# A change to a kernel

A Trainium2 kernel in raw Bass. Each change is traced through the code before it is run; then its result is given, and at the end why.

## The inputs

From the reference program:

~~~python
D_MODEL = 1024
BATCH = 1
SEQ = 512
DEPTH = 2
DEC_BATCH = 8
DEC_SEQ = 1
PAST_LEN = 4096
PAGE_SIZE = 128
N_HEADS = 8
N_KV = 2
HPG = N_HEADS // N_KV
HEAD_DIM = 64
CMP_BLOCK = 32
CMP_STRIDE = 16
CMP_HIDDEN = 64
SEL_BLOCK = 64
N_SEL = 16
WINDOW = 512
QBLOCK = 64
D_A = D_MODEL // 4
CONV_A = 3
D_C = D_MODEL // 4
CONV_C = 31
N_BUCKETS = 32
MAX_DIST = 128
N_MEM = 256
X_HEADS = 4
X_HEAD_DIM = 128
D_FF = -(-8 * D_MODEL // (3 * 256)) * 256
Q_W = N_HEADS * HEAD_DIM
KV_W = 6 * N_KV * HEAD_DIM
NG_W = 3 * N_HEADS
A_W = 3 * D_A
C_W = 2 * D_C
MG_W = 3 * D_MODEL
P_IN = Q_W + KV_W + NG_W + A_W + C_W + MG_W
SPLITS = (Q_W, Q_W + KV_W, Q_W + KV_W + NG_W, Q_W + KV_W + NG_W + A_W, Q_W + KV_W + NG_W + A_W + C_W)
NEG_INF = -1e30
SEL_FORCE = 1e6
SEL_NEG = -1e9
RMS_EPS = 1e-6
LN_EPS = 1e-5
kernel_name = 'hybrid_nsa_shortconv_conformer_decoder_step'
~~~

The reference program's inputs, by name, type and shape:

~~~text
x_prompt: float32 [1, 512, 1024]
x_sample: float32 [8, 1, 1024]
mem_prompt: float32 [1, 256, 1024]
cache_kv: float32 [2, 320, 128, 4, 2, 64]
page_table: int32 [8, 32]
cache_win: float32 [2, 8, 512, 2, 2, 64]
state_conv_a: float32 [2, 8, 2, 256]
state_conv_c: float32 [2, 8, 30, 256]
cache_mem: float32 [2, 8, 256, 2, 4, 128]
rel_bias: float32 [32, 8]
norm_g: float32 [2, 6, 1024]
mem_norm_g: float32 [2, 1024]
w_in: float32 [2, 1024, 5656]
conv_a_w: float32 [2, 3, 256]
conv_c_w: float32 [2, 31, 256]
conv_c_b: float32 [2, 256]
conv_c_ln_g: float32 [2, 256]
conv_c_ln_b: float32 [2, 256]
cmp_w1: float32 [2, 2, 2048, 64]
cmp_b1: float32 [2, 2, 64]
cmp_w2: float32 [2, 2, 64, 64]
cmp_b2: float32 [2, 2, 64]
cmp_pe: float32 [2, 2, 32, 64]
w_nsa_out: float32 [2, 512, 1024]
w_a_out: float32 [2, 256, 1024]
w_c_out: float32 [2, 256, 1024]
w_o: float32 [2, 1024, 1024]
w_xq: float32 [2, 1024, 512]
w_xkv: float32 [2, 1024, 1024]
w_xo: float32 [2, 512, 1024]
w_ffn_in: float32 [2, 1024, 5632]
w_ffn_out: float32 [2, 2816, 1024]
~~~

## The kernel

This version passes the check below. Parts that the changes do not touch are left out, as marked.

~~~python
from contextlib import ExitStack, contextmanager
import numpy as np
import concourse.bass as bass
from concourse import mybir
F32 = mybir.dt.float32
F32R = mybir.dt.float32r
I32 = mybir.dt.int32
U32 = mybir.dt.uint32
ALU = mybir.AluOpType
ACT = mybir.ActivationFunctionType
AX = mybir.AxisListType
P = 128
D_MODEL = 1024
KC = D_MODEL // P
SEQ = 512
NB = 8
TOK = SEQ + NB
HALF = TOK // 2
# ... lines 19 to 23 left out
N_HEADS, N_KV, HD = 8, 2, 64
HPG = N_HEADS // N_KV
# ... lines 26 to 43 left out
U_MIX, U_MG, U_OUT, U_WO, U_XKV, U_XQ, U_XO, U_FI, U_FO, U_END = 0, 20, 44, 52, 60, 68, 72, 80, 124, 148
RING = 4
SLOTS = 4
GATES = U_OUT - U_MG
EARLY = 16
# ... lines 49 to 60 left out
def shape_constants():
# ... lines 62 to 67 left out
    rows = np.concatenate([
# ... lines 69 to 90 left out
def build(nc, A, O):
# ... lines 92 to 94 left out
    def sem(name):
        s = owner[-1].enter_context(nc.semaphore(name))
        sems.append(s)
        return s
# ... lines 99 to 107 left out
                def _(e):
                    e.dma_reset()
                    for s in sems[first:]:
                        e.sem_clear(s)
# ... lines 112 to 118 left out
    with stack:
        xT = sb(stack, "xT", [P, KC, TOK])
        act_hi_at = (nc.sbuf_base + 31) // 32 * 32
        act_hi = sb(stack, "act_hi", [P, KC, TOK], F32R)
        act_lo_at = (nc.sbuf_base + 31) // 32 * 32
# ... lines 124 to 129 stand in the diff
        w_lo = sb(stack, "w_lo", [P, 2, KC * P], F32R)
        ident = sb(stack, "ident", [P, P])
# ... lines 132 to 143 left out
        pg = stack.enter_context(nc.psum_tensor("pg", [P, 2, 2, 512], F32))
        pn = stack.enter_context(nc.psum_tensor("pn", [P, 2, 512], F32))
        pa = [stack.enter_context(nc.psum_tensor(f"pa{i}", [P, 512], F32)) for i in range(2)]
# ... lines 147 to 151 left out
        raw_full = [sem(f"raw_full{i}") for i in range(RING)]
        whi_ready, w_ready = sem("whi_ready"), sem("w_ready")
# ... lines 154 to 162 left out
        def unit_parts(v):
# ... lines 164 to 177 left out
            if u < U_WO:
                col = slice(P * (u - U_OUT), P * (u - U_OUT) + P)
# ... lines 180 to 199 left out
        def copies(v):
            u = v % U_END
            return 2 if u < 4 else 4 if U_OUT <= u < U_WO else 1
        def landed(v):
            return 16 * sum(copies(x) for x in range(v % RING, v + 1, RING))
        def tile_of(v):
            L, u = divmod(v, U_END)
            assert not U_MG <= u < U_OUT
            u = u if u < U_FO else U_FO + (u - U_FO) // 3
# ... lines 209 to 215 stand in the diff
            for v in range(lo, min(hi, V_ALL)):
                if v >= RING:
                    if is_split(v - RING):
                        e.wait_ge(w_ready, split_at[v - RING] + 1)
                    else:
                        e.wait_ge(unit_done, v - RING + 1)
                for dst, src in unit_parts(v):
                    e.dma_start(dst, src).then_inc(raw_full[v % RING], 16)
        def split_hi(e, v):
            if v >= V_ALL or not is_split(v):
                return
            n = split_at[v]
            e.wait_ge(raw_full[v % RING], landed(v))
            if n >= 2:
                e.wait_ge(unit_done, SPLIT[n - 2] + 1)
            dst, src = w_hi[:, n % 2, :], w_raw[:, v % RING, :]
            (e.copy(dst, src) if e is nc.scalar else e.tensor_copy(dst, src)).then_inc(whi_ready, 1)
        def split_lo(e, v):
            if v >= V_ALL or not is_split(v):
                return
            n = split_at[v]
            e.wait_ge(whi_ready, n + 1)
            e.tensor_tensor(w_lo[:, n % 2, :], w_raw[:, v % RING, :], w_hi[:, n % 2, :].bitcast(F32), ALU.subtract).then_inc(w_ready, 1)
        def whole(e, v):
            e.wait_ge(raw_full[v % RING], landed(v))
# ... lines 241 to 248 left out
        def unit_pe(e, v, operand, k0=0, kn=KC, first=True, last=True, widths=(HALF, HALF), chunk=None):
            if is_split(v):
                s = split_at[v]
                e.wait_ge(w_ready, s + 1)
# ... lines 253 to 271 left out
        class Norm:
# ... lines 273 to 278 left out
            def gain(self, c):
                at = V_GAIN + KC * self.k + c
                return vecs_all[:, self.L, at:at + 1]
            def square_of(self, c):
                return self.sq[:, 0 if c == 0 else 1 + (c - 1) % (SLOTS - 1), :]
            def act_square(self, e, c, src):
# ... lines 285 to 289 left out
                dst = self.square_of(c)
                e.activation(halves(dst) if len(src.shape) == 3 else dst, src, ACT.Square).then_inc(sq_ready, 1)
# ... lines 292 to 318 left out
            def dve_scaled(self, e, c, src):
# ... lines 320 to 324 left out
                e.scalar_tensor_tensor(self.t[:, n % SLOTS, :], src, self.gain(c), self.bc, ALU.mult, ALU.mult).then_inc(t_ready, 1)
            def end_post(self, e, c):
                n = KC * self.i + c
                e.wait_ge(t_ready, n + 1)
                e.tensor_tensor(xT[:, c, :], xT[:, c, :], self.t[:, n % SLOTS, :], ALU.add).then_inc(ended[n % 2], 1)
# ... lines 330 to 332 left out
            def act_high(self, e, c):
                e.activation(act_hi[:, c, :], xT[:, c, :], ACT.Copy, scale=self.gain(c)).then_inc(hi_ready, 1)
            def dve_low(self, e, c):
                e.wait_ge(hi_ready, KC * self.i + c + 1)
                e.scalar_tensor_tensor(act_lo[:, c, :], xT[:, c, :], self.gain(c), act_hi[:, c, :].bitcast(F32), ALU.mult, ALU.subtract).then_inc(lo_ready, 1)
# ... lines 338 to 376 left out
        def convert_hi(e, n, dst, src, scale=1.0):
            e.activation(dst, src, ACT.Copy, scale=scale).then_inc(op_hi, 1)
        def convert_lo(e, n, dst, src, high, scale=1.0):
            e.wait_ge(op_hi, n + 1)
            e.scalar_tensor_tensor(dst, src, scale, high.bitcast(F32), ALU.mult, ALU.subtract).then_inc(op_lo, 1)
        def mix_stage(block, L, S):
# ... lines 383 to 387 left out
            w1l, w2l, w2z, ng_l, ng_h, ng_r, ng_mm, ng_th, ng_sc = S["mix_sems"]
# ... lines 389 to 409 left out
            def _(e):
                if L == 0:
                    for c in range(1, KC - 1):
                        N.pool_acc(e, c)
                    N.pool_rstd(e)
                else:
                    e.wait_ge(unit_done, v0)
                e.memset(w2[:], 0.0).then_inc(w2z, 1)
            @block.scalar
            def _(e):
                if L == 0:
                    split_hi(e, 0)
                    split_hi(e, 1)
                    for c in range(KC):
                        N.act_high(e, c)
                        N.act_square(e, c, xT[:, c, :])
                for u in range(1, U_MG):
                    split_hi(e, v0 + u + 1)
                e.wait_ge(ng_l, 16)
                e.copy(ng_hi[:], ng_raw[:]).then_inc(ng_h, 1)
                e.wait_ge(ng_sc, 1)
                e.activation(th[:], th[:], ACT.Tanh, scale=0.5).then_inc(ng_th, 1)
# ... lines 432 to 456 left out
            def _(e):
                for u in range(U_MG):
                    unit_pe(e, v0 + u, (act_hi, act_lo), chunk=N.low_chunk if u == 0 else late_tail(N) if u == 1 else None)
                    if u == 1:
                        N.pe_spread(e)
                e.wait_ge(ng_r, 1)
                for k in range(KC):
                    wk = slice(k * P, (k + 1) * P)
                    for n, (w, x) in enumerate(((ng_lo, act_hi), (ng_hi, act_lo), (ng_hi, act_hi))):
                        for h in range(2):
                            mm = e.matmul(pa[h][:, 0:HALF], w[:, wk], x[:, k, h * HALF:(h + 1) * HALF],
                                          start=k == 0 and n == 0, stop=k == KC - 1 and n == 2)
                mm.then_inc(ng_mm, 1)
# ... lines 470 to 480 left out
        def layer_buffers(L):
            S = {"b4": ExitStack(), "b3": ExitStack(), "b2": ExitStack(), "mix_sems": mix_sems[L],
# ... lines 483 to 498 left out
        with phase_semaphores(), ExitStack() as scope:
# ... lines 500 to 524 left out
            with nc.Block() as block:
                @block.sync
                def _(e):
# ... lines 528 to 530 left out
                    for dst, src in ((ident[:], C["ident"]), (rows_oh[:], C["rows"]), (line1h[:], C["line"]), (grp[:], C["grp"]),
                                     (ov[:], C["ov"]), (iota[:], C["iota"]), (jrow[:], C["jrow"]), (flip[:], C["flip"])):
                        e.dma_start(dst, src.ap()).then_inc(ld, 16)
# ... lines 534 to 560 left out
                def _(e):
                    e.memset(minus_half[:], -0.5).then_inc(fill, 1)
                    e.wait_ge(fill, 1)
                    e.wait_ge(m_sqs, 3)
                    e.tensor_tensor(m_rstd[:], m_ms[:], minus_half[:, 0:2], ALU.pow).then_inc(m_pow, 1)
                @block.scalar
                def _(e):
                    e.wait_ge(ldx, 48)
                    for t in range(2):
                        if t:
                            e.wait_ge(m_sqs, 1)
                        e.activation(m_sq[:], m_nat[:, t, :], ACT.Square, accum_out=m_ms[:, t:t + 1]).then_inc(m_sqs, 1)
                @block.vector
                def _(e):
# ... lines 575 to 598 left out
                    for t in range(5):
                        w = P if t < 4 else NB
                        for q in range(2):
                            e.wait_ge(tr_done, n + 1)
                            src = pa[n % 2][:].rearrange("p (c w) -> p c w", c=4)[:, :, 0:w]
                            e.tensor_copy(xT[:, 4 * q:4 * q + 4, P * t:P * t + w], src).then_inc(tr_used, 1)
# ... lines 605 to 650 left out
        S = layer_buffers(0)
        with nc.Block() as block:
            mix_stage(block, 0, S)
        for L in range(DEPTH):
          with phase_semaphores():
            S["cm_in"] = sem("cm_in")
            S["ffn_sems"] = sem("th_f"), sem("hf"), sem("lo_f"), sem("t1_f"), sem("t2_f")
            pem, cbs = sem("pem"), sem("cbs")
            vecs = vecs_all[:, L]
            w1l, w2l = S["mix_sems"][0:2]
            z, oac, u_c, us_c, w1, w2, b2row, cbias, gateT, k_new, nat_new, q_blk = (S[n] for n in (
                "z", "oac", "u_c", "us_c", "w1", "w2", "b2row", "cbias", "gateT", "k_new", "nat_new", "q_blk"))
            Z_K, Z_A, Z_C = 4, 10, 16
            upto_b2 = S["b2"]
            nat = sb(upto_b2, f"nat{L}", [P, 5, KV_W])
            ends = sb(upto_b2, f"ends{L}", [38, 2, 2 * P])
            gate_n = sb(upto_b2, f"gate_n{L}", [P, QT, NG_W])
            with ExitStack() as scope:
# ... lines 669 to 677 left out
                with nc.Block() as block:
                    @block.sync
                    def _(e):
# ... lines 681 to 690 left out
                        e.dma_start(o_layer("kv_prompt").rearrange("o i (t p) k g d -> p (o i t) (k g d)", p=P), nat[:, 0:4, 0:512]).then_inc(outs, 16)
                        e.dma_start(o_layer("win_prompt").rearrange("o i (t p) k g d -> p (o i t) (k g d)", p=P), nat[:, 0:4, 512:768]).then_inc(outs, 16)
                        e.dma_start(o_layer("kv_sample").rearrange("o b i k g d -> (o b i) (k g d)"), nat[0:NB, 4, 0:512]).then_inc(outs, 16)
                        e.dma_start(o_layer("win_sample")[:, :, WINDOW - 1:WINDOW].rearrange("o b w k g d -> (o b w) (k g d)"), nat[0:NB, 4, 512:768]).then_inc(outs, 16)
# ... lines 695 to 733 left out
                    def _(e):
                        e.activation(th[:], z[:, Z_C + 2:Z_C + 4, :], ACT.Tanh, scale=0.5).then_inc(tanh_c, 1)
                        n = 0
                        for t in range(5):
                            w = P if t < 4 else NB
                            for q in range(2):
                                e.wait_ge(nt_done, n + 1)
                                mm = e.copy(nat[0:w, t, 512 * q:512 + 256 * q], pa[n % 2][0:w, 0:512 - 256 * q])
                                if q == 1 and t < 4:
                                    mm = e.copy(gate_n[:, t, :], pa[n % 2][:, 256:256 + NG_W])
                                mm.then_inc(nt_used, 1)
# ... lines 745 to 752 stand in the diff
                            mm = e.copy(cb[:, i:i + 1], src)
                        mm.then_inc(cbs, 1)
                    @block.vector
                    def _(e):
# ... lines 757 to 759 left out
                        e.tensor_tensor(u_a[:, :, CA - 1:], z[:, Z_A + 4:Z_A + 6, :], z[:, Z_A:Z_A + 2, :], ALU.mult).then_inc(ua_ready, 1)
                        e.wait_ge(tanh_c, 1)
                        e.scalar_tensor_tensor(u_c[:, :, CC - 1:], th[:], 1.0, z[:, Z_C:Z_C + 2, :], ALU.add, ALU.mult).then_inc(uc_ready, 1)
# ... lines 763 to 802 left out
            NCH = SEQ // STRIDE
            with phase_semaphores(), ExitStack() as outer:
              with ExitStack() as scope:
                ck = sb(outer, "ck", [P, NCH])
                cv = sb(outer, "cv", [NCH, P])
# ... lines 808 to 815 left out
                N0 = S["norm0"]
                def side_by_side(e, kv):
                    for q in range(2):
                        for g in range(2):
# ... lines 820 to 825 stand in the diff
                        for tt in range(5):
                            w, at_ = (P, tt * P) if tt < 4 else (NB, SEQ)
                            cut = ident[:] if tt < 4 else ident[:, P - NB:P]
                            mm = e.matmul(N0.bc[:, at_:at_ + w], N0.r[:, tt:tt + 1].broadcast_to([P, P]), cut, start=True, stop=True)
                        mm.then_inc(rn_bc, 1)
                        e.wait_ge(pr_used, 8)
                        for kv in range(2):
                            for i in range(8):
                                mm = e.matmul(pg[:, 0, 0, kv * 64:(kv + 1) * 64], w1[:, kv, i, :], pairs[:, i, 2 * kv:2 * kv + 2, :],
                                              start=i == 0, stop=i == 7)
                        mm.then_inc(comp, 1)
                        e.wait_ge(hid, 1)
                        e.matmul(pa[0][:, 0:NCH], w2[:, 0, :], pairs[:, 0, 0, :], start=True, stop=True)
                        e.matmul(pa[1][0:NCH, 0:P], pairs[:, 0, 1, :], w2[:, 1, :], start=True, stop=True).then_inc(cmp2, 1)
# ... lines 840 to 845 stand in the diff
                            e.copy(second[g * 64:(g + 1) * 64, :, 0:NCH], src[64:128, :, g, :]).then_inc(half2, 1)
                        e.wait_ge(pre, 1)
                        e.activation(thp[:], first[:, :, 0:NCH], ACT.Tanh, scale=0.5).then_inc(thd, 1)
                        e.wait_ge(cmp2, 1)
                        e.activation(ck[:], pa[0][:, 0:NCH], ACT.Identity, bias=vecs[:, V_B2:V_B2 + 1]).then_inc(ck_ready, 1)
                    @block.vector
                    def _(e):
                        link = lambda i: dve_chain(e, i)
                        link(e.memset(second[:], 0.0))
# ... lines 855 to 860 stand in the diff
                            link(e.tensor_copy(first[g * 64:(g + 1) * 64, :, 0:NCH], src[0:64, :, g, :]))
                        e.wait_ge(half2, 2)
# ... lines 863 to 868 left out
                        e.tensor_tensor(cv[:], pa[1][0:NCH, 0:P], b2row[0:NCH, :], ALU.add).then_inc(cv_ready, 1)
              with ExitStack() as scope:
                toep_h = sb(scope, "toep_h", [P, 2, SEQ])
                s_lg = sb(scope, "s_lg", [P, 2, 2, SEQ])
# ... lines 873 to 877 left out
                pT = sb(scope, "pT", [P, 2, 2, SEQ])
                pTc = sb(scope, "pTc", [NCH, 2, P])
                toep_l = [sem("toep_l0"), sem("toep_l1")]
                logit, lg_read, expd, ptr, ptr_used, pv, o_read = (sem(n) for n in (
                    "logit", "lg_read", "expd", "ptr", "ptr_used", "pv", "o_read"))
                probs, ptc_used, gate_half, gate_read, gate_ev = (sem(n) for n in ("probs", "ptc_used", "gate_half", "gate_read", "gate_ev"))
                NG, GSLOT, EACH = EARLY, 4, 2
                g_out = [sem(f"g_out{i}") for i in range(GSLOT)]
                STEPS = 2 * QT
                NSTEP = STEPS * HPG
                vg = L * U_END + U_MG
                def step(n):
                    i, k = divmod(n, STEPS)
                    g, t = divmod(k, QT)
                    return i, g, t, n % 2, slice(g * HD, (g + 1) * HD), (t + 1) * P, 7 + 8 * t
                def quanta(n):
                    return range(min(EACH * (n + 1), 4 * NG), min(EACH * (n + 2), 4 * NG))
                def finished(n):
                    first = 0 if n == 0 else EACH * n + 1
                    last = 4 * NG if n == NSTEP - 1 else min(EACH * (n + 1) + 1, 4 * NG)
                    return range(first, last)
                def gate_slot(u):
                    return z[:, Z_A + u % GSLOT, :]
                with nc.Block() as block:
                    @block.sync
# ... lines 903 to 908 stand in the diff
                                u, part = divmod(j, 4)
# ... lines 910 to 916 stand in the diff
                        for slot in range(GSLOT):
                            e.wait_ge(g_out[slot], 16 * (NG // GSLOT))
                        e.wait_ge(outs, 16 * 11)
                    @block.tensor
                    def _(e):
                        def score(n):
                            i, g, t, s, r, w, nc_ = step(n)
                            if n:
                                e.wait_ge(lg_read, n)
                                if n >= 2:
# ... lines 927 to 933 stand in the diff
                            e.wait_ge(probs, n + 1)
                            if n:
                                e.wait_ge(ptr_used, 2 * n)
                                e.wait_ge(ptc_used, n)
                            for b in range(2):
                                for kt in range(t + 1):
                                    e.transpose(pn[:, b, kt * P:(kt + 1) * P], s_lg[:, s, b, kt * P:(kt + 1) * P], ident[:])
                            e.transpose(pa[1][0:nc_, 0:P], s_cm[:, s, 0:nc_], ident[:]).then_inc(ptr, 1)
                        def values(n):
                            i, g, t, s, r, w, nc_ = step(n)
                            if n + 1 < NSTEP:
                                e.wait_ge(lg_read, n + 2)
                            e.wait_ge(ptr_used, 2 * n + 2)
                            if n:
                                e.wait_ge(o_read, n)
                            out = pa[0][r, 0:P]
                            for b in range(2):
                                for kt in range(t + 1):
                                    col = 128 * (3 if b == 0 else 5) + g * HD
                                    e.matmul(out, nat[:, kt, col:col + HD], pT[:, s, b, kt * P:(kt + 1) * P],
                                             start=b == 0 and kt == 0, stop=False)
                            e.wait_ge(ptc_used, n + 1)
                            e.matmul(out, cv[0:nc_, r], pTc[0:nc_, s, :], start=False, stop=True).then_inc(pv, 1)
                        def gate(j):
# ... lines 958 to 970 stand in the diff
                                mm.then_inc(unit_done, 1)
                        e.wait_ge(ck_ready, 1)
# ... lines 973 to 976 left out
                        for n in range(NSTEP):
# ... lines 978 to 980 left out
                            for at_, j in enumerate(quanta(n)):
                                if at_ == 1:
# ... lines 983 to 987 left out
                    def _(e):
                        link = lambda x: dve_chain(e, x)
                        def read(n):
                            i, g, t, s, r, w, nc_ = step(n)
# ... lines 992 to 1001 left out
                        def normalise(n):
                            i, g, t, s, r, w, nc_ = step(n)
# ... lines 1004 to 1006 left out
                            head = i + g * HPG
# ... lines 1008 to 1011 left out
                            e.tensor_scalar(s_cm[:, s, 0:nc_], s_cm[:, s, 0:nc_], cf[:, 0:1], None, ALU.mult)
                            e.tensor_scalar(s_lg[:, s, 1, 0:w], s_lg[:, s, 1, 0:w], cf[:, 2:3], None, ALU.mult).then_inc(probs, 1)
                        def copy(n):
                            i, g, t, s, r, w, nc_ = step(n)
                            e.wait_ge(ptr, n + 1)
                            e.tensor_copy(pT[:, s, 1, 0:w], pn[:, 1, 0:w]).then_inc(ptr_used, 1)
                        def keep(n):
                            i, g, t, s, r, w, nc_ = step(n)
                            e.wait_ge(pv, n + 1)
                            e.tensor_copy(oac[r, i, t * P:(t + 1) * P], pa[0][r, 0:P]).then_inc(o_read, 1)
                        def gate_take(n):
                            for j in finished(n):
                                u, part = divmod(j, 4)
                                h, late = divmod(part, 2)
# ... lines 1026 to 1031 left out
                                else:
                                    e.wait_ge(unit_done, vg + u + 1)
                                half = slice(h * HALF, (h + 1) * HALF)
                                e.tensor_tensor(gate_slot(u)[:, half], pg[:, 1, h, 0:HALF], S["factor"][:, half], ALU.mult).then_inc(gate_read, 1)
                        read(0)
                        normalise(0)
                        for n in range(NSTEP):
                            copy(n)
                            if n + 1 < NSTEP:
                                read(n + 1)
                            gate_take(n)
# ... lines 1043 to 1048 stand in the diff
                            i, g, t, s, r, w, nc_ = step(n)
                            e.wait_ge(lg_read, n + 1)
                            for b in range(2):
                                e.activation(s_lg[:, s, b, 0:w], s_lg[:, s, b, 0:w], ACT.Exp, bias=nmx[:, s, b:b + 1], accum_out=den[:, s, 1 + b:2 + b])
                            e.activation(s_cm[:, s, 0:nc_], s_cm[:, s, 0:nc_], ACT.Exp, bias=nmx[:, s, 2:3], accum_out=den[:, s, 0:1]).then_inc(expd, 1)
                        def copy(n):
                            i, g, t, s, r, w, nc_ = step(n)
                            e.wait_ge(ptr, n + 1)
                            if n >= 2:
                                e.wait_ge(pv, n - 1)
                            e.copy(pT[:, s, 0, 0:w], pn[:, 0, 0:w]).then_inc(ptr_used, 1)
                            e.copy(pTc[0:nc_, s, :], pa[1][0:nc_, 0:P]).then_inc(ptc_used, 1)
                        def gates(n):
                            for j in finished(n):
# ... lines 1063 to 1068 left out
                                e.activation(gate_slot(u)[:, half], gate_slot(u)[:, half], ACT.Tanh, scale=0.5).then_inc(gate_ev, 1)
# ... lines 1070 to 1076 left out
            with phase_semaphores(), ExitStack() as scope:
# ... lines 1078 to 1080 left out
                sel = sb(scope, "sel", [P, NB, 8, 2, P])
# ... lines 1082 to 1087 left out
                place = (4, 5, 6, 7, 0, 1, 2, 3)
                wstag = at(f"wstag{L}", [P, 4, 512], F32, offset=x_at + 2 * REGION * 4)
                cv_at = (nc.sbuf_base + 31) // 32 * 32
                cv = sb(scope, "cvs", [P, NB, 2, P])
# ... lines 1092 to 1128 left out
                psT = sb(scope, "psT", [P, 2, 9, 16])
# ... lines 1130 to 1142 left out
                def conv_taps(e, lo, hi):
                    link = lambda i: dve_chain(e, i)
                    for x in range(lo, min(hi, TAPS)):
                        tap, c = x // 2, x % 2
                        w = vecs[:, V_CC + x:V_CC + x + 1]
                        for dst, src in ((y_c[:, c, 0:SEQ], u_c[:, c, tap:tap + SEQ]), (y_c[:, c, SEQ:], us_c[:, c, tap, :])):
                            if tap == 0:
                                link(e.tensor_scalar(dst, src, w, vecs[:, V_CB + c:V_CB + c + 1], ALU.mult, ALU.add))
                            else:
                                link(e.scalar_tensor_tensor(dst, src, w, dst, ALU.mult, ALU.add))
                kturn, kev, sdone, bq_s, q_mx, q_exp, q_p, q_tr, q_ev, q_pv = (sem(n) for n in (
                    "kturn", "kev", "sdone", "bq_s", "q_mx", "q_exp", "q_p", "q_tr", "q_ev", "q_pv"))
                WSTEPS, LAG = STEPS + NB, 5
                MEAN_AT, VAR_AT, SPREAD_AT = 12, 13, 14
# ... lines 1157 to 1163 stand in the diff
                    return (m - off) // 16 if m >= off and (m - off) % 16 == 0 and (m - off) // 16 < NB else None
                def fetch(e, n, which):
# ... lines 1166 to 1171 left out
                def evict(e, m, g, copy):
                    rows = slice(g * HD, (g + 1) * HD)
                    e.wait_ge(turned, m + 1)
                    if m < STEPS:
# ... lines 1176 to 1178 left out
                        src = pg[rows, 0, m % 2, :].rearrange("p (n i q) -> p q i n", i=8, q=2)
# ... lines 1180 to 1185 left out
                def keep_half(e, n, mine, part):
# ... lines 1187 to 1191 left out
                    for g in range(2):
                        dst = (first if part == 0 else second)[g * 64:(g + 1) * 64, :, t * P:(t + 1) * P]
# ... lines 1194 to 1199 left out
                def sel_rows(t):
                    return P if t != 6 else 64
# ... lines 1202 to 1218 left out
                with nc.Block() as block:
                    @block.sync
                    def _(e):
                        fetch(e, 0, (0, 1, 2, 3, 8, 9, 10, 11))
                        for n in range(1, NT):
                            fetch(e, n, range(16))
                        for b in range(NB):
                            if b % 4 == 0:
                                e.wait_ge(turned, 8 * (NT - 1 + b // 4))
                            e.dma_start(win[:, b], A["cache_win"][L:L + 1, b:b + 1].rearrange("l o (p t) k g d -> (l o p) t (k g d)", t=4)).then_inc(win_in[b // 4], 16)
                        for b in range(NB):
                            gather(e, b, 0)
                            load_units(e, vl + b + RING, vl + b + RING + 1)
                    @block.tensor
                    def _(e):
# ... lines 1234 to 1280 left out
                        def late_gate(j):
                            u, part = divmod(j, 4)
                            h, late = divmod(part, 2)
# ... lines 1284 to 1289 stand in the diff
                                mm = e.matmul(pg[:, 1, h, 0:HALF], w_raw[:, v % RING, k * P:(k + 1) * P], act_f[:, k, h * HALF:(h + 1) * HALF],
                                              start=k == 0, stop=k == KC - 1)
                            if part == 1:
                                mm.then_inc(late_half, 1)
                            if part == 3:
                                mm.then_inc(unit_done, 1)
                        def score_c(b):
                            e.wait_ge(ck_s, b + 1)
                            e.matmul(pa[0][0:64, 0:256], qpad[:, b, :], ck[:, b % 2, :], start=b == 0, stop=b == NB - 1, skip_group_check=True).then_inc(sc_s, 1)
# ... lines 1299 to 1342 left out
                        e.matmul(pg[:, 0, 1, 0:64], nat_new[:, 640:768], new8[:], start=False, stop=True, skip_group_check=True).then_inc(ocw_s, 1)
                        e.wait_ge(ocw_k, 1)
                        def ktile(m):
# ... lines 1346 to 1350 left out
                            for t in range(4 * hh, 4 * hh + 4):
                                rows, c0 = sel_rows(t), sel_cols(t) - 512 * hh
# ... lines 1353 to 1365 left out
                        def conv_mean():
                            e.wait_ge(yc_ready, 1)
                            e.wait_ge(late_read, 2 * LATE)
# ... lines 1369 to 1379 left out
                        def conv_spread():
                            e.wait_ge(dgcc, 1)
                            for h in range(2):
                                mm = e.matmul(pg[:, 1, h, 0:HALF], ones[:], diag_c[:, h * HALF:(h + 1) * HALF], start=True, stop=True)
                            mm.then_inc(rbc, 1)
                        def pturn(q):
# ... lines 1386 to 1388 left out
                            for t in range(8):
                                w, c0 = sel_rows(t), sel_cols(t)
                                e.transpose(pa[1][0:w, t * 16:(t + 1) * 16], sl[:, c0:c0 + w], ident[0:16, 0:16])
                            e.transpose(pa[1][0:NB, 128:144], newq[:, q % 2, :], ident[0:16, 0:16]).then_inc(q_tr, 1)
                        def values(q):
                            e.wait_ge(q_ev, q + 1)
                            for g in range(2):
                                out = pa[0][g * HD:(g + 1) * HD]
                                for j in range(2):
                                    b = 2 * q + j
                                    at_b = slice(b * 4, b * 4 + 4)
                                    e.matmul(out[:, at_b], nat_new[:, 384 + g * HD:384 + (g + 1) * HD], psT[0:NB, q % 2, 8, j * 8 + g * 4:j * 8 + g * 4 + 4],
                                             start=q == 0 and j == 0, stop=False, skip_group_check=True)
                                    for t in range(8):
                                        rows = sel_rows(t)
                                        mm = e.matmul(out[:, at_b], sel[0:rows, place[b], t, 1, g * HD:(g + 1) * HD],
                                                      psT[0:rows, q % 2, t, j * 8 + g * 4:j * 8 + g * 4 + 4], start=False, stop=t == 7, skip_group_check=True)
                            mm.then_inc(q_pv, 1)
                        also = {MEAN_AT: conv_mean, VAR_AT: conv_variance, SPREAD_AT: conv_spread}
                        for j in range(4, 8):
                            late_gate(j)
                        for m in range(2 * NB + 1):
# ... lines 1411 to 1425 left out
                    def _(e):
                        e.wait_ge(msc, 1)
                        e.tensor_tensor(r_c[:], ms_c[:], minus_half[:], ALU.pow).then_inc(rc, 1)
                    @block.scalar
                    def _(e):
                        fetch(e, 0, (4, 5, 6, 7, 12, 13, 14, 15))
                        for m in range(WSTEPS + 8):
                            if m < WSTEPS:
                                evict(e, m, 0, e.copy)
# ... lines 1435 to 1440 stand in the diff
                            if (b := at_step(m, 28)) is not None:
                                e.wait_ge(cmp_s, b + 1)
# ... lines 1443 to 1450 left out
                        e.copy(pcT[:].rearrange("p t r -> p (t r)"), pn[:, 1, 128:256]).then_inc(w_ev, 1)
# ... lines 1452 to 1465 left out
                        e.activation(sq_c[:], y_c[:], ACT.Tanh, scale=0.5).then_inc(thv, 1)
                        exps(NQ - 1)
                    @block.vector
                    def _(e):
# ... lines 1470 to 1555 left out
                        for h in range(2):
# ... lines 1557 to 1559 left out
                            else:
                                e.wait_ge(late_half, 1)
                            e.tensor_tensor(late_slot(0)[:, half], pg[:, 1, h, 0:HALF], S["factor"][:, half], ALU.mult).then_inc(late_read, 1)
# ... lines 1563 to 1580 left out
                        def keep(q):
# ... lines 1582 to 1587 left out
                            e.tensor_copy(psT[0:NB, q % 2, 8, :], pa[1][0:NB, 128:144]).then_inc(q_ev, 1)
                        def late_take(u, h):
                            if h == 0:
                                e.wait_ge(late_half, u + 1)
# ... lines 1592 to 1594 left out
                            e.tensor_tensor(late_slot(u)[:, half], pg[:, 1, h, 0:HALF], S["factor"][:, half], ALU.mult).then_inc(late_read, 1)
# ... lines 1596 to 1600 left out
                        def conv_power():
# ... lines 1602 to 1608 left out
                            e.tensor_scalar(diag_c[:, SEQ:TOK], ident[:, 0:NB], r_c[:, 4:5], None, ALU.mult).then_inc(dgcc, 1)
# ... lines 1610 to 1655 left out
            with ExitStack() as scope:
# ... lines 1657 to 1700 left out
                with nc.Block() as block:
                    @block.sync
                    def _(e):
                        for m in range(KC):
                            for i in range(2):
                                e.dma_start(G[:, m + KC * i, :], gate_dram.ap()[m + KC * i]).then_inc(g_in[m], 16)
                        load_units(e, v0 + U_OUT + RING, v0 + U_WO + RING)
                        e.wait_ge(unit_done, v0 + U_WO)
                        e.dma_start(mem_f[:].rearrange("p c m -> p (c m)"), mem_dram.ap()).then_inc(mem_in, 16)
                        load_units(e, v0 + U_WO + RING, v0 + U_XO)
                        e.wait_ge(unit_done, v0 + U_XQ + 1)
                        for b in range(NB):
                            e.dma_start(cmem[:, b], A["cache_mem"][L:L + 1, b:b + 1].rearrange("l o (t p) k h d -> p (l o t) (k h d)", p=P)
                                        ).then_inc(S["cm_in"], 16)
                        load_units(e, v0 + U_XO, v0 + U_XO + RING)
                    @block.gpsimd
                    def _(e):
                        post_pool(e, N1, N2)
                    @block.scalar
                    def _(e):
                        for m in range(KC):
                            e.activation(room[:, m, :], room[:, m, :], ACT.Tanh, scale=0.5).then_inc(g_tanh, 1)
# ... lines 1723 to 1726 left out
                        for m in range(KC):
# ... lines 1728 to 1731 left out
                            e.copy(halves(Y[:, m, :]), out_tile(v)).then_inc(evacuated(v), 1)
                        def keep_kv(i):
                            v = v0 + U_XKV + i
                            e.wait_ge(unit_done, v + 1)
                            e.copy(kvT[:, i, :], pg[:, tile_of(v) % 2, 0, 0:N_MEM]).then_inc(evacuated(v), 1)
# ... lines 1737 to 1800 left out
            with phase_semaphores(), ExitStack() as scope:
                kvT, qx, ox, cmem, cm_in = S["kvT"], S["qx"], S["ox"], S["cmem"], S["cm_in"]
                sb(scope, "cmem_room", [P, NB, 2, 2 * XH * XD])
                with ExitStack() as inner:
# ... lines 1805 to 1815 left out
                    XSCALE = XD ** -0.5
# ... lines 1817 to 1819 left out
                    with nc.Block() as block:
                        @block.sync
                        def _(e):
                            e.wait_ge(mn_cp, 4)
                            e.dma_start(O["mem_kv_prompt"][L:L + 1].rearrange("l o (t p) k h d -> p (l o t) (k h d)", p=P), mnat[:]).then_inc(m_out, 16)
                            e.wait_ge(m_out, 16)
# ... lines 1826 to 1896 left out
                        def _(e):
                            for t in range(QT + 1):
                                if t < QT:
# ... lines 1900 to 1902 left out
                                    for h in range(XH):
                                        mm = e.activation(px[:, t % 2, h, :], pg[:, t % 2, h // 2, (h % 2) * N_MEM:(h % 2 + 1) * N_MEM], ACT.Exp,
                                                          scale=XSCALE, bias=mxx[:, t % 2, h:h + 1], accum_out=dnx[:, t % 2, h:h + 1])
# ... lines 1906 to 1977 left out
            if L + 1 < DEPTH:
                S = layer_buffers(L + 1)
# ... lines 1980 to 1982 left out
                def _(e):
                    load_units(e, v0 + U_XO + RING, v0 + U_END + RING)
                @block.gpsimd
                def _(e):
                    post_pool(e, N3, N4)
                    post_pool(e, N5, next0)
# ... lines 1989 to 2075 left out
                    def _(e):
                        split_hi(e, v0 + U_END + 1)
                        post_then_pre_act(e, N5, next0)
# ... lines 2079 to 2084 left out
                def _(e):
                    for n in range(10):
                        t, q = n // 2, n % 2
                        w = P if t < QT else NB
                        if n >= 2:
                            e.wait_ge(y_cp, n - 1)
                        for c in range(4):
                            mm = e.transpose(pa[n % 2][0:w, c * P:(c + 1) * P], xT[:, 4 * q + c, t * P:t * P + w], ident[:])
                        mm.then_inc(y_tr, 1)
                @block.vector
                def _(e):
                    for n in range(10):
                        t, q = n // 2, n % 2
                        w = P if t < QT else NB
                        e.wait_ge(y_tr, n + 1)
                        e.tensor_copy(rows_out[0:w, t, q * 512:(q + 1) * 512], pa[n % 2][0:w, :]).then_inc(y_cp, 1)
                @block.sync
                def _(e):
                    for t in range(QT):
                        e.wait_ge(y_cp, 2 * t + 2)
                        e.dma_start(O["y_prompt"].rearrange("o (t p) d -> t p (o d)", p=P)[t], rows_out[:, t, :]).then_inc(y_out, 16)
                    e.wait_ge(y_cp, 10)
                    e.dma_start(O["y_sample"].rearrange("b o d -> (b o) d"), rows_out[0:NB, QT, :]).then_inc(y_out, 16)
                    e.wait_ge(y_out, 16 * (QT + 1))
# ... lines 2109 to 2132 left out
~~~

## The check

Each version is built for the chip and then run in the instruction-level simulator with its race detector on. The run must end, and the outputs must be finite and agree with the reference within bounds. A version can fail by a data race, a semaphore race, a deadlock, NaN or inf, wrong values, a read of memory that it has not written, or a refusal by the build. The simulator fills memory that was never written with NaN and refuses most reads of bytes that still belong to an earlier tile.

## Change 1, to the kernel above

~~~diff
--- before.py
+++ after.py
@@ -124,6 +124,7 @@
         act_lo = sb(stack, "act_lo", [P, KC, TOK], F32R)
         act_f = nc.alloc_sbuf_tensor_at("act_f", [P, KC, TOK], F32, offset=act_hi_at)
         room = nc.alloc_sbuf_tensor_at("room", [P, KC, TOK], F32, offset=act_lo_at)
+        crossed = nc.alloc_sbuf_tensor_at("crossed", [P, HPG + 1, SEQ], F32, offset=act_lo_at)
         w_raw = sb(stack, "w_raw", [P, RING, KC * P])
         w_hi_at = (nc.sbuf_base + 31) // 32 * 32
         w_hi = sb(stack, "w_hi", [P, 2, KC * P], F32R)
@@ -209,7 +210,7 @@
             return L * TILES_L + (u if u < U_MG else u - GATES)
         def is_split(v):
             u = v % U_END
-            return not (U_MG <= u < U_WO or U_XKV <= u < U_XQ)
+            return not (U_MG + EARLY <= u < U_WO or U_XKV <= u < U_XQ)
         SPLIT = [v for v in range(V_ALL) if is_split(v)]
         split_at = {v: i for i, v in enumerate(SPLIT)}
         def load_units(e, lo, hi):
@@ -745,8 +746,6 @@
                                 n += 1
                         e.wait_ge(nt_used, 10)
                         e.copy(nat_new[:], nat[0:NB, 4, :]).then_inc(nt_used, 1)
-                        for c in range(KC):
-                            e.activation(act_f[:, c, :], xT[:, c, :], ACT.Copy, scale=S["norm0"].gain(c))
                         e.wait_ge(pem, 1)
                         for i in range(4):
                             src = pg[64:128, 1, 0, i:i + 1] if i % 2 else pg[0:64, 1, 0, i:i + 1]
@@ -820,6 +819,11 @@
                             src = z[g * HD:(g + 1) * HD, Z_K + kv, 0:SEQ].rearrange("p (n i q) -> p q i n", i=8, q=2)[:, q]
                             dst = pairs[q * HD:(q + 1) * HD, :, 2 * kv + g, :]
                             (e.copy(dst, src) if e is nc.scalar else e.tensor_copy(dst, src)).then_inc(pr_used, 1)
+                def cross_over(e, g):
+                    for i in range(HPG + 1):
+                        src = z[g * HD:(g + 1) * HD, i if i < HPG else Z_K + 4, 0:SEQ]
+                        dst = crossed[(1 - g) * HD:(2 - g) * HD, i, :]
+                        e.copy(dst, src) if e is nc.scalar else e.tensor_copy(dst, src)
                 with nc.Block() as block:
                     @block.tensor
                     def _(e):
@@ -840,6 +844,7 @@
                     @block.scalar
                     def _(e):
                         side_by_side(e, 1)
+                        cross_over(e, 1)
                         e.wait_ge(comp, 1)
                         src = pg[:, 0, 0, 0:128].rearrange("p (k g n) -> p k g n", k=2, g=2)
                         for g in range(2):
@@ -855,6 +860,7 @@
                         side_by_side(e, 0)
                         e.wait_ge(rn_bc, 1)
                         e.tensor_copy(S["factor"][:], N0.bc)
+                        cross_over(e, 0)
                         e.wait_ge(comp, 1)
                         src = pg[:, 0, 0, 0:128].rearrange("p (k g n) -> p k g n", k=2, g=2)
                         for g in range(2):
@@ -903,6 +909,7 @@
                     def _(e):
                         for g in range(2):
                             e.dma_start(toep_h[:, g, :], toep_dram.ap()[g * HPG]).then_inc(toep_l[g], 16)
+                        load_units(e, vg + RING, vg + RING + 2)
                         for n in range(NSTEP):
                             i, g, t, _, _, _, _ = step(n)
                             for j in finished(n):
@@ -910,7 +917,8 @@
                                 if part == 3:
                                     e.wait_ge(gate_ev, 2 * u + 2)
                                     e.dma_start(gate_dram.ap()[u], gate_slot(u)).then_inc(g_out[u % GSLOT], 16)
-                                    load_units(e, vg + u + RING, vg + u + RING + 1)
+                                    if u + 2 < NG:
+                                        load_units(e, vg + u + RING + 2, vg + u + RING + 3)
                             if t == QT - 1 and i + 1 < HPG:
                                 e.wait_ge(lg_read, n + 1)
                                 e.dma_start(toep_h[:, g, :], toep_dram.ap()[i + 1 + g * HPG]).then_inc(toep_l[g], 16)
@@ -927,7 +935,8 @@
                                     e.wait_ge(o_read, n - 1)
                             q = z[r, i, t * P:(t + 1) * P]
                             e.matmul(pg[:, 0, 0, 0:w], q, z[r, Z_K + 2, 0:w], start=True, stop=True)
-                            e.matmul(pg[:, 0, 1, 0:w], q, z[r, Z_K + 4, 0:w], start=True, stop=True)
+                            x = slice((1 - g) * HD, (2 - g) * HD)
+                            e.matmul(pg[:, 0, 1, 0:w], crossed[x, i, t * P:(t + 1) * P], crossed[x, HPG, 0:w], start=True, stop=True)
                             e.matmul(pa[0][:, 2 * P:2 * P + nc_], q, ck[r, 0:nc_], start=True, stop=True).then_inc(logit, 1)
                         def turn(n):
                             i, g, t, s, r, w, nc_ = step(n)
@@ -958,13 +967,15 @@
                             u, part = divmod(j, 4)
                             h, late = divmod(part, 2)
                             v = vg + u
+                            at_ = split_at[v]
                             if part == 0:
-                                whole(e, v)
+                                e.wait_ge(w_ready, at_ + 1)
                             if late == 0 and u:
                                 e.wait_ge(gate_read, 2 * u + h - 1)
                             for k in range(4 * late, 4 * late + 4):
-                                mm = e.matmul(pg[:, 1, h, 0:HALF], w_raw[:, v % RING, k * P:(k + 1) * P], act_f[:, k, h * HALF:(h + 1) * HALF],
-                                              start=k == 0, stop=k == KC - 1)
+                                for m, (w, x) in enumerate(((w_lo, act_hi), (w_hi, act_lo), (w_hi, act_hi))):
+                                    mm = e.matmul(pg[:, 1, h, 0:HALF], w[:, at_ % 2, k * P:(k + 1) * P], x[:, k, h * HALF:(h + 1) * HALF],
+                                                  start=k == 0 and m == 0, stop=k == KC - 1 and m == 2)
                             if part == 1:
                                 mm.then_inc(gate_half, 1)
                             if part == 3:
@@ -1043,6 +1054,11 @@
                             if n + 1 < NSTEP:
                                 normalise(n + 1)
                             keep(n)
+                    @block.gpsimd
+                    def _(e):
+                        for u in range(1, NG):
+                            split_hi(e, vg + u)
+                            split_lo(e, vg + u)
                     @block.scalar
                     def _(e):
                         def exps(n):
@@ -1157,7 +1173,7 @@
                 NQ = 4
                 vl = L * U_END + U_MG + EARLY
                 LATE = GATES - EARLY
-                late_half, late_read = sem("late_half"), sem("late_read")
+                late_half, late_read, operand_in = sem("late_half"), sem("late_read"), sem("operand_in")
                 def late_slot(u):
                     return room[:, u, :]
                 def at_step(m, off):
@@ -1284,6 +1300,8 @@
                             v = vl + u
                             if part == 0:
                                 whole(e, v)
+                            if j == 0:
+                                e.wait_ge(operand_in, KC)
                             if late == 0 and u:
                                 e.wait_ge(late_read, 2 * u + h - 1)
                             for k in range(4 * late, 4 * late + 4):
@@ -1435,6 +1453,8 @@
                             for t in range(2):
                                 if (b := at_step(m, 12 + 8 * t)) is not None:
                                     keep_half(e, 2 * b + t, c_act, 1)
+                            if (c := at_step(m, 15)) is not None:
+                                e.activation(act_f[:, c, :], xT[:, c, :], ACT.Copy, scale=S["norm0"].gain(c)).then_inc(operand_in, 1)
                             if (b := at_step(m, 23)) is not None:
                                 e.wait_ge(pre_s, b + 1)
                                 e.activation(second[:, :, 0:2 * P], first[:], ACT.Tanh, scale=0.5).then_inc(th_s, 1)
~~~

### Trace

1. The hunks, in order.
 - `crossed` [128, 5, 512] F32 is placed at `act_lo_at`.
 - `is_split` now also holds for units 20..35 of each layer, which renumbers `split_at`.
 - The fill of `act_f` from `xT` leaves the scalar queue of the transposing block.
 - `cross_over(e, g)` is new: 5 copies from `z` into `crossed`. The scalar engine calls it with g=1, the vector engine with g=0.
 - Sync loads two units at the start, then runs two further ahead.
 - `score` takes its second product from `crossed` on the opposite 64 partitions, into bank `pg[:, 0, 1]`.
 - `gate` waits on `w_ready` and makes three products from `w_lo`/`w_hi` and `act_hi`/`act_lo` into `pg[:, 1, h]`.
 - A new gpsimd body runs `split_hi` and `split_lo` for u=1..15.
 - `operand_in` is new. Scalar fills `act_f` in the later block, and `late_gate(0)` waits for 8.

2. Is unit `vg` split by anyone, given that gpsimd starts at u=1? In the mix stage the scalar runs `split_hi(e, v0 + u + 1)` for u up to 19, so its last call is v0+20 = `vg`. That call used to return early at `not is_split(v)` and now does the work. The matching `split_lo` sits in omitted vector lines. The same pairing must already feed `unit_pe` for units up to 19, but the last index is not printed.

3. Gpsimd splits by hand. Let n0 = `split_at[vg]`.
 - u=1: n = n0+1. It waits `raw_full[1]`, then `unit_done` for SPLIT[n0-1] = vg-1, which is finished.
 - u=2: n-2 = n0, so it waits `unit_done >= vg+1`, which the tensor engine gives at part 3 of u=0.
 - u=15: it waits for unit vg+13.
 - Slot n%2 is therefore rewritten only after its old reader has finished. `split_lo` waits `whi_ready >= n+1` even though both run on one engine, which orders the eight cores across the read of `w_hi`. All operands are in SBUF, so no PSUM rule applies to gpsimd.

4. Loads. Before the change, u=0..15 loaded vg+4..vg+19. Now the opening call loads vg+4 and vg+5, and u=0..13 load vg+6..vg+19. The set is the same, and the next block continues at `vl + b + RING` = vg+20.
 - vg+4 waits `w_ready` for vg. vg+5 waits for vg+1, which gpsimd splits without any gate.
 - After u has finished, vg+u+6 waits for the split of vg+u+2. That split needs only unit vg+u to be done, and `gate_ev >= 2*u+2` already implies it.
 - At u=13, vg+19 waits for the split of vg+15, which needs vg+13. No cycle appears.

5. `w_ready` against the tensor engine: u=1 needs n0+2, given by gpsimd's first split. The increments come from one gpsimd queue, each after its own `whi_ready` wait, so the count is unambiguous inside this block. Blocks separate it from the mix-stage increments. For the later U_WO units the index has shifted by 16 in layer 0 and by 32 in layer 1, both even numbers, and SPLIT[n-2] for the first of them is vg+14, long finished.

6. Do the two row groups in `score` collide in PSUM? The product with `q` on rows r goes to `pg[:, 0, 0]`. The product on rows x goes to `pg[:, 0, 1]`, a different 2 KiB bank (512 floats). The third, on rows r, goes to `pa[0]`, another bank. The Trainium skill's PSUM page objects to two row tiles only when they share a bank; here they do not. Operands agree in partitions: for g=0, x = 64..127, and both `crossed[x, i, ...]` and `crossed[x, HPG, ...]` lie there.

7. `crossed` contents: for g=1, source rows 64..127 of `z` go to partitions 0..63; for g=0, rows 0..63 go to 64..127. Slots 0..3 hold the queries and slot 4 holds `Z_K + 4`. The writers use disjoint partitions, and the block's end precedes `score`. The window product itself receives the right values.

8. What else lives at those bytes? `act_lo` is [128, 8, 520] at 4 bytes: 2080 bytes per chunk and 16640 per partition, starting at `act_lo_at`. `crossed` covers 5*512*4 = 10240 bytes from the same address. Chunks 0..3 end at 8320, and chunk 4 spans 8320..10400. So chunks 0..3 are wholly overwritten, and chunk 4 is overwritten except for its last 160 bytes (40 elements).

9. Is `act_lo` still needed after `cross_over`? Before the change the gates read `act_f`, built over `act_hi`, so the low part was dead after the mix stage. Now `gate` has `(w_hi, act_lo)` and reads `x[:, k, h * HALF:(h + 1) * HALF]` for k = 0..7. This runs in the attention block, one block after `cross_over`.
 - First trip, j=0 (u=0, h=0, k=0..3): the `act_lo` operand at k=0, columns 0..259, is `crossed[:, 0, 0:260]`, that is, queries of the other group.
 - Middle trip, part 1, k=4..7: k=4 still reads `crossed` bytes (columns 0..259 of chunk 4 start at byte 8320, inside slot 4, which spans 8192..10240). k=5..7 are the true low parts.
 - Last trip, u=15, h=1: the same bytes, still query and key values.

10. Does any printed line restore `act_lo` in between? `dve_low` is the printed writer, and it belongs to the norm stage. The attention block itself cannot restore it, because `score` needs `crossed` up to the last step. The two uses overlap for the whole block.

11. Size of the error. The proper low part is the residue left after float32r rounding, tiny beside the activation. In its place stand full query and key projections, multiplied by the full `w_hi` and summed over more than half of the 1024 inputs. The sum is then multiplied by `factor` and passed through Tanh. The 16 early gate tiles of both layers are wrong by far more than rounding. The data in `crossed` is finite and written, so neither NaN nor an unwritten read follows.

12. Is it a race? The writes to `crossed` end with their block, and in the attention block both names are only read. The overwrite is ordered, so the race detector has nothing to report there.

13. Moved `act_f` fill: `at_step(m, 15)` yields c=0..7 at m=15, 31, ..., 127, eight increments that match `operand_in >= KC`. The early gates that read `act_hi` are finished in an earlier block. Tensor order around `late_gate(0)` is left out, so whether scalar steps up to 127 depend on it cannot be settled from the print.

14. Weighing. The semaphore and ring arithmetic of the new splits closes, and so do the PSUM banks. The overlay of `crossed` on a live `act_lo` is certain on every schedule and gives finite, wrong gates. A builder objection to float32r reads of bytes written as plain float32, or a stall around `operand_in`, is only possible. The forecast is wrong values.

Verdict before the run: it gives wrong values (chance of passing: 3 in 100).

### Result

The version read memory that it had not written, or went out of bounds.

~~~text
RuntimeError: Attempt to read data for sbuf tensor act_lo (id: 8) accessed memory that's potentially conflicting with
  - crossed_51 (line 127, 
~~~

## Trying a fix

Steps 8 to 10 found this fault: `gate` reads `act_lo` where `crossed` (line 127, the declaration at `act_lo_at`) was written last, hence `crossed_51`. The message is cut there. Both must live through attention, so `crossed` needs its own 10240 bytes.

~~~diff
--- before.py
+++ after.py
@@ -125,5 +125,4 @@
         act_f = nc.alloc_sbuf_tensor_at("act_f", [P, KC, TOK], F32, offset=act_hi_at)
         room = nc.alloc_sbuf_tensor_at("room", [P, KC, TOK], F32, offset=act_lo_at)
-        crossed = nc.alloc_sbuf_tensor_at("crossed", [P, HPG + 1, SEQ], F32, offset=act_lo_at)
         w_raw = sb(stack, "w_raw", [P, RING, KC * P])
         w_hi_at = (nc.sbuf_base + 31) // 32 * 32
@@ -805,4 +804,5 @@
                 ck = sb(outer, "ck", [P, NCH])
                 cv = sb(outer, "cv", [NCH, P])
+                crossed = sb(outer, "crossed", [P, HPG + 1, SEQ])
                 pairs = sb(scope, "pairs", [P, 8, 4, NCH])
                 first = sb(scope, "first", [P, 2, NCH + 1])
~~~

`outer` spans both the block that fills `crossed` and the attention block, so `act_lo` keeps its low parts for all early gates and `score` still finds its crossed operands. The main risk is space: 10240 more bytes per partition beside `s_lg`, `pT` and `nat`, with the total not fully printed; the later block's 65536-byte `sel` suggests room. A hidden stall at `operand_in` is a smaller risk. A pass is likely. Chance of passing: 76 in 100.

The patched version was refused by the build.

~~~text
AssertionError: ran out of SBUF while allocating tensor pT (dt.float32[128, 2, 2, 512]); need 8192B, have 3272B (base=226072, top=229344)
  line 2150, in kernel: build(nc, ins, outs)
  line 884, in build: pT = sb(scope, "pT", [P, 2, 2, SEQ])
  line 118, in sb: return scope.enter_context(nc.sbuf_tensor(name, shape, dt))
~~~

### A second try, on top of the first

The first cause stands untested, because its patch fell short on space. `pT` needs 8192 bytes and 3272 are left (base=226072, top=229344), while `crossed` adds 10240. With `pTc` at 1024 the shortfall is about 226072 + 9216 - 229344 = 5944, so at most about 4290 new bytes fit: two of the five slots. Dead bytes must hold the queries. `nat` holds the transposed values, so prompt columns of `z` chunks `Z_K + 3` and `Z_K + 5` are likely dead, and those of `Z_K` and `Z_K + 1` are after `side_by_side`. The four queries go there, and only the key keeps a new 2048-byte tile. Both engines must see `pr_used` at 8 before writing, since each reads one compression chunk on all partitions.

~~~diff
--- before.py
+++ after.py
@@ -804,5 +804,6 @@
                 ck = sb(outer, "ck", [P, NCH])
                 cv = sb(outer, "cv", [NCH, P])
-                crossed = sb(outer, "crossed", [P, HPG + 1, SEQ])
+                crossed = sb(outer, "crossed", [P, SEQ])
+                q_cross = (Z_K + 3, Z_K + 5, Z_K + 1, Z_K)
                 pairs = sb(scope, "pairs", [P, 8, 4, NCH])
                 first = sb(scope, "first", [P, 2, NCH + 1])
@@ -821,7 +822,9 @@
                             (e.copy(dst, src) if e is nc.scalar else e.tensor_copy(dst, src)).then_inc(pr_used, 1)
                 def cross_over(e, g):
+                    e.wait_ge(pr_used, 8)
                     for i in range(HPG + 1):
                         src = z[g * HD:(g + 1) * HD, i if i < HPG else Z_K + 4, 0:SEQ]
-                        dst = crossed[(1 - g) * HD:(2 - g) * HD, i, :]
+                        other = slice((1 - g) * HD, (2 - g) * HD)
+                        dst = z[other, q_cross[i], 0:SEQ] if i < HPG else crossed[other, :]
                         e.copy(dst, src) if e is nc.scalar else e.tensor_copy(dst, src)
                 with nc.Block() as block:
@@ -937,5 +940,5 @@
                             e.matmul(pg[:, 0, 0, 0:w], q, z[r, Z_K + 2, 0:w], start=True, stop=True)
                             x = slice((1 - g) * HD, (2 - g) * HD)
-                            e.matmul(pg[:, 0, 1, 0:w], crossed[x, i, t * P:(t + 1) * P], crossed[x, HPG, 0:w], start=True, stop=True)
+                            e.matmul(pg[:, 0, 1, 0:w], z[x, q_cross[i], t * P:(t + 1) * P], crossed[x, 0:w], start=True, stop=True)
                             e.matmul(pa[0][:, 2 * P:2 * P + nc_], q, ck[r, 0:nc_], start=True, stop=True).then_inc(logit, 1)
                         def turn(n):
~~~

`act_lo` stays whole, and 2048 new bytes fit within the room left. `pr_used` reaches 8 from four copies on each engine, none of which waits for `cross_over`, so the new wait closes no cycle. The gates use `z` from `Z_A` on, outside the four chunks, and columns from `SEQ` stay untouched. The risks are a left-out reader of a prompt value chunk and a stall at `operand_in` that the first fault hid; a pass is still likelier. Chance of passing: 74 in 100.

The patched version passed the check.

The pass confirms that `act_lo` and the moved operands can coexist; the patched version was not run on a chip. It cures the fault. It adds one order: each engine's `cross_over` now waits for both engines' `side_by_side`. The first try's "`crossed` needs its own 10240 bytes" is false: 2048 new bytes sufficed. That the four `z` chunks were dead rested on left-out lines, as did the first try's guess at room.

## Why change 1 failed

The deciding rule is the check's own: most reads of bytes that still belong to another tile are refused. `room` shares the address of `act_lo` too, but before the change the gates read only `act_f`, over `act_hi`. That the refused read is the `k=0` product in `gate` is likely, not printed. By the code a chip would take queries and keys as low parts and give wrong gates (not run).

The trace in hindsight. Steps 8 to 10 reached the real cause, with the right overlay. The forecast failed in steps 11 and 12, which asked only whether the bytes were finite and whether the overwrite was ordered: "neither NaN nor an unwritten read follows" and "the race detector has nothing to report there". The stated check also "refuses most reads of bytes that still belong to an earlier tile". That rule was not tested, and it acts at the read, before any output can be compared. Quoting it beside `(w_hi, act_lo)` would have given a refused read as the forecast.

Step 9 has a small slip: for h=1 the bytes are not "the same". Columns 260 to 519 of chunk 4 span bytes 9360 to 10400, and the last 160 bytes are still true low parts.

Of the two doubts in step 14, the stall did not occur: the patched version leaves `operand_in` as the change has it and ran to the end. The other, float32r reads of bytes written as plain float32 through `crossed`, is not tested by the pass, since `crossed` no longer lies under `act_lo`.

To carry over. When a change places a new tensor over an existing one, list every read under the old name that follows a write under the new name to the same bytes, including reads that the same change adds; if no write under the old name comes between, this simulator refuses most such reads before wrong values can appear. Before moving the tensor to fresh space, add up what the later allocations still need.
